# A change to a kernel

A Trainium2 kernel in Tile. Each change is traced through the code before it is run; then its result is given, and at the end why.

## The inputs

From the reference program:

~~~python
D_MODEL = 1024
BATCH = 1
SEQ = 512
DEPTH = 1
CHUNK = 64
CONV_CH = D_MODEL
CONV_WIDTH = 31
SG_WIDTH = D_MODEL
SG_HEADS = 8
SG_HEAD_DIM = SG_WIDTH // SG_HEADS
SG_BLOCK = 128
N_GROUPS = 4
EXPERTS_PER_GROUP = 8
N_EXPERTS = N_GROUPS * EXPERTS_PER_GROUP
TOP_K = 2
D_EXPERT = D_MODEL // 2
EXPERT_BLOCK = 256
IN_COLS = 2 * CONV_CH + 2 * SG_WIDTH + 2 * D_MODEL
EPS = 1e-6
kernel_name = "hybrid_conformer_gmlp_hmoe_block"
_drawn_inputs = setup_inputs
def setup_inputs(seed: int = 0) -> dict:
    key = jax.random.key(seed)
    ks = jax.random.split(key, 28)
    L, D = DEPTH, D_MODEL
    nrm = lambda k, shape, s: jax.random.normal(k, shape, jnp.float32) * s
    return {
        "x": nrm(ks[0], (BATCH, SEQ, D), 1.0),
        "norm_mix_g": 1.0 + nrm(ks[1], (L, D), 0.02),
        "w_in": nrm(ks[2], (L, D, IN_COLS), D ** -0.5),
        "b_in": nrm(ks[3], (L, IN_COLS), 0.02),
        "conv_w": nrm(ks[4], (L, CONV_WIDTH, CONV_CH), CONV_WIDTH ** -0.5),
        "conv_b": nrm(ks[5], (L, CONV_CH), 0.02),
        "conv_ln_g": 1.0 + nrm(ks[6], (L, CONV_CH), 0.02),
        "conv_ln_b": nrm(ks[7], (L, CONV_CH), 0.02),
        "w_conv_out": nrm(ks[8], (L, CONV_CH, D), CONV_CH ** -0.5),
        "b_conv_out": nrm(ks[9], (L, D), 0.02),
        "sg_ln_g": 1.0 + nrm(ks[10], (L, SG_WIDTH), 0.02),
        "sg_ln_b": nrm(ks[11], (L, SG_WIDTH), 0.02),
        "w_sg": nrm(ks[12], (L, SG_HEADS, SG_BLOCK, SG_BLOCK), SG_BLOCK ** -0.5),
        "b_sg": 1.0 + nrm(ks[13], (L, SG_HEADS, SG_BLOCK), 0.02),
        "w_sg_out": nrm(ks[14], (L, SG_WIDTH, D), SG_WIDTH ** -0.5),
        "b_sg_out": nrm(ks[15], (L, D), 0.02),
        "w_out": nrm(ks[16], (L, D, D), D ** -0.5),
        "b_out": nrm(ks[17], (L, D), 0.02),
        "norm_ffn_g": 1.0 + nrm(ks[18], (L, D), 0.02),
        "w_router_group": nrm(ks[19], (L, D, N_GROUPS), D ** -0.5),
        "b_router_group": nrm(ks[20], (L, N_GROUPS), 0.01),
        "w_router_expert": nrm(ks[21], (L, D, N_EXPERTS), D ** -0.5),
        "b_router_expert": nrm(ks[22], (L, N_EXPERTS), 0.01),
        "w_expert_gate": nrm(ks[23], (L, N_EXPERTS, D, D_EXPERT), D ** -0.5),
        "w_expert_up": nrm(ks[24], (L, N_EXPERTS, D, D_EXPERT), D ** -0.5),
        "w_expert_down": nrm(ks[25], (L, N_EXPERTS, D_EXPERT, D), D_EXPERT ** -0.5),
        "norm_final_g": 1.0 + nrm(ks[26], (D,), 0.02),
    }
def setup_inputs(seed=0):
    import zlib
    import numpy as np
    out = dict(_drawn_inputs(seed))
    spreads = {}
    factors = {'conv_ln_g': 17.69,
     'conv_ln_b': 19.413,
     'b_conv_out': 13.057,
     'sg_ln_g': 23.862,
     'sg_ln_b': 22.137,
     'b_sg': 21.276,
     'b_router_group': 34.952,
     'b_router_expert': 23.284,
     'norm_final_g': 7.834,
     'conv_b': 2.85,
     'b_sg_out': 8.0,
     'b_out': 7.282,
     'norm_ffn_g': 6.158}
    for name, (base, spread) in spreads.items():
        noise = np.random.default_rng([zlib.crc32(name.encode()), seed]).standard_normal(out[name].shape)
        drawn = base * np.exp(spread * noise) if base else spread * noise
        out[name] = __import__('jax').numpy.asarray(drawn.astype(out[name].dtype))
    for name, factor in factors.items():
        out[name] = (out[name] * factor).astype(out[name].dtype)
    return out
~~~

## The kernel

This version passes the check below. Parts that the changes do not touch are left out, as marked.

~~~python
from contextlib import ExitStack
import numpy as np
import concourse.bass as bass
import concourse.tile as tile
from concourse import mybir
F32 = mybir.dt.float32
FR = mybir.dt.float32r
I32 = mybir.dt.int32
F16 = mybir.dt.float16
AF = mybir.ActivationFunctionType
ALU = mybir.AluOpType
AX = mybir.AxisListType
PSUM = bass.MemoryType.PSUM
DRAM = bass.MemoryType.DRAM
T, D, NB, KT, H, CW = 512, 1024, 4, 8, 8, 31
NE, NG, EPG, DE = 32, 4, 8, 512
NCH = 36
NS, NBIG, DEEP = 2, 17, 2
ORDER = "sb" * 3 + "sbb" * 6 + "s" * 6
EPS = 1e-6
PAD = CW - 1
BIG = 1.0e30
(V_BA1, V_BA2, V_BU, V_BGB, V_BGA, V_BCO, V_BSO, V_CB, V_CG, V_CBB, V_SG, V_SB) = range(12)
R_GM, R_BV, R_GF, R_BO, R_GN, R_BS, R_BR = (0, 1024, 2048, 3072, 4096, 5120, 6144)
ROWS = 6144 + 36
def pack(x, norm_mix_g, w_in, b_in, conv_w, conv_b, conv_ln_g, conv_ln_b, w_conv_out, b_conv_out,
# ... lines 27 to 32 left out
    def proj(w):
        return w[0].reshape(KT, 128, 8, 128).transpose(2, 1, 0, 3)
    def chunk(t0, t1):
        return np.concatenate([t0, t1], axis=2).reshape(128, 2048)
# ... lines 37 to 49 left out
    cw = a["conv_w"][0].reshape(CW, 8, 128).transpose(2, 1, 0).reshape(128, 8 * CW)
    wr = np.concatenate([a["w_router_group"][0], a["w_router_expert"][0]], axis=1)
    wr = wr.reshape(KT, 128, 36).transpose(1, 0, 2).reshape(128, KT * 36)
    cst = np.concatenate([np.stack(vs).transpose(2, 0, 1).reshape(128, 96), cw, wr], axis=1)
    rows = np.concatenate([a["norm_mix_g"][0], bi[3].reshape(-1), a["norm_ffn_g"][0], a["b_out"][0],
                           a["norm_final_g"], a["b_sg"][0].reshape(-1), a["b_router_group"][0],
                           a["b_router_expert"][0]])[None]
    wsg = a["w_sg"][0].transpose(2, 0, 1).reshape(128, 1024)
    gu = np.stack([a["w_expert_gate"][0], a["w_expert_up"][0]], axis=1).reshape(NE, 2, 2, 4, 128, DE)
    gu = gu.transpose(0, 2, 4, 1, 3, 5).reshape(NE, 2, 128, 4096)
    dn = a["w_expert_down"][0].reshape(NE, 1, 4, 128, D).transpose(0, 1, 3, 2, 4).reshape(NE, 1, 128, 4096)
    wexp = np.concatenate([gu, dn], axis=1)
    return {"x": a["x"][0], "wmix": np.stack(ch), "cst": cst, "rows": rows, "wsg": wsg, "wexp": wexp}
def body(tc, nc, d, out, dbg=None):
    es = ExitStack()
    pe, act, dve, pool, sp = nc.tensor, nc.scalar, nc.vector, nc.gpsimd, nc.sync
    dbg = dbg or {}
    x, wmix, cst, rows, wsg, wexp = (d[k] for k in ("x", "wmix", "cst", "rows", "wsg", "wexp"))
    def mk(name, bufs=1, **k):
        return es.enter_context(tc.tile_pool(name=name, bufs=bufs, **k))
    keep = mk("keep")
    mp, mq = ExitStack(), ExitStack()
    big = mq.enter_context(tc.tile_pool(name="big", bufs=3))
    wsp = mq.enter_context(tc.tile_pool(name="wsp", bufs=3))
    stg = mq.enter_context(tc.tile_pool(name="stg", bufs=2))
    tmp = mp.enter_context(tc.tile_pool(name="tmp", bufs=2, side="right"))
    ddr = mk("ddr", space=DRAM)
    es.enter_context(tc.manual_schedule())
    h2d = ddr.tile([T, D], F32, name="h2d")
    yd = ddr.tile([2 * T, D], F32, name="yd")
    ident = keep.tile([128, 128], F32, name="ident")
    cs = keep.tile([128, 96 + 8 * CW + KT * 36], F32, name="cs")
    eps = keep.tile([128, 1], F32, name="eps")
    vec = lambda v, j: cs[:, v * 8 + j:v * 8 + j + 1]
    cw = lambda j, t: cs[:, 96 + j * CW + t:96 + j * CW + t + 1]
    wr = cs[:, 96 + 8 * CW:].rearrange("p (k c) -> p k c", k=KT)
    def rowb(c0, n):
        return bass.AP(tensor=rows.tensor, offset=rows.offset + c0, ap=[[0, 128], [1, n]])
    def rsqrt(dst, v, tmp, scale=1.0):
        act.activation(dst, v, AF.Sqrt, bias=eps, scale=scale)
        dve.tensor_scalar(tmp, v, scale, EPS, ALU.mult, ALU.add)
        dve.reciprocal(dst, dst)
        dve.scalar_tensor_tensor(tmp, dst, -0.5, tmp, ALU.mult, ALU.mult)
        dve.tensor_tensor(tmp, tmp, dst, ALU.mult)
        dve.scalar_tensor_tensor(dst, tmp, 1.5, dst, ALU.add, ALU.mult)
    ps = mk("ps", 6, space=PSUM)
    ps2 = mk("ps2", 2, space=PSUM)
    def acc():
        return ps.tile([128, 512], F32, name="acc", tag="acc")
    def aux():
        return ps2.tile([128, 512], F32, name="aux", tag="aux")
    F, HI, LO = {}, {}, {}
    def stage(i):
        if i < NCH:
            F[i] = stg.tile([128, 2048], F32, name=f"f{i}", tag="f")
            sp.dma_start(F[i], wmix[i])
    def split_into(i, src, np_, he=None):
        HI[i] = wsp.tile([128, 2048], FR, name=f"hi{i}", tag="hi")
        LO[i] = wsp.tile([128, 2048], FR, name=f"lo{i}", tag="lo")
        if he is None:
            act.activation(HI[i], src, AF.Copy)
        else:
            he.tensor_copy(HI[i], src)
        n = 2048 - np_
# ... lines 114 to 116 left out
        if np_:
            pool.tensor_tensor(LO[i][:, n:], src[:, n:], h[:, n:], ALU.subtract)
    def split(i, np_=1024, he=None):
        if i < NCH:
            split_into(i, F[i], np_, he)
    def w3(i):
        r = lambda t: t.rearrange("p (k c) -> p k c", k=KT)
        return r(HI[i]), r(LO[i])
    xs = big.tile([128, NB, D], F32, name="xs", tag="st")
    gr = tmp.tile([1, D], F32, name="gr", tag="wg", bufs=1)
# ... lines 127 to 135 left out
    vali = keep.tile([128, 8], F32, name="vali")
    slot = keep.tile([128, 128], F32, name="slot")
    i8 = keep.tile([128, 8], F32, name="i8")
    for t_, pat, base, mul in ((vali, [[128, 8]], 1, 1), (slot, [[1, 128]], 0, 0), (i8, [[1, 8]], 0, 0)):
        pool.iota(t_, pattern=pat, base=base, channel_multiplier=mul, allow_small_or_imprecise_dtypes=True)
    dve.tensor_scalar(ident, slot, 1.0, vali[:, 0:1], ALU.add, ALU.is_equal)
    desc = keep.tile([128, NE], F32, name="desc")
    pool.iota(desc, pattern=[[-1, NE]], base=NE, channel_multiplier=0, allow_small_or_imprecise_dtypes=True)
    dve.tensor_scalar(desc, desc, 1.0 / 64, None, ALU.mult)
    kre, kce, hf01 = (keep.tile([128, n], F32, name=q) for q, n in (("kre", NE), ("kce", 2), ("hf01", 1)))
# ... lines 146 to 151 left out
    ones = keep.tile([128, 128], F32, name="ones")
    pool.memset(ones, 1.0)
    gp = [aux(), aux()]
    for hf in range(2):
        pe.matmul(gp[hf], ones[:1], gr[:, hf * 512:hf * 512 + 512], start=True, stop=True)
    tri16 = keep.tile([128, 128], F16, name="tri16")
    ones16 = keep.tile([128, 128], F16, name="ones16")
    ecol = keep.tile([NE, 128], F16, name="ecol")
# ... lines 160 to 162 left out
    st = tmp.tile([128, 3 * NB + 1], F32, name="st1", tag="st1", bufs=1)
    act.activation(st[:, 3 * NB:], eps, AF.Sqrt)
    hT = big.tile([128, 2, KT, T], FR, name="hT", tag="st")
    cv = big.tile([128, 2, KT, T], F32, name="cv", tag="st")
    cA, cY = cv[:, 0], cv[:, 1]
    def evac_hl(hi, lo, p):
        act.activation(hi, p, AF.Copy)
        dve.tensor_tensor(lo, p, hi.bitcast(F32), ALU.subtract)
    def head_a(b):
        sq = tmp.tile([128, D], F32, name="sq", tag="bv", bufs=1)
        act.activation(sq, xs[:, b], AF.Square, accum_out=st[:, b:b + 1])
        rsqrt(st[:, NB + b:NB + b + 1], st[:, b:b + 1], st[:, 2 * NB + b:2 * NB + b + 1], 1.0 / D)
    def head_s(b):
        for hf in range(2):
            xx = xs[:, b, hf * 512:hf * 512 + 512]
            dve.scalar_tensor_tensor(xx, xx, st[:, NB + b:NB + b + 1], gp[hf], ALU.mult, ALU.mult)
    def head_b(b):
        for hf in range(2):
            p = acc()
            for k in range(4):
                kk = hf * 4 + k
                pe.transpose(p[:, k * 128:(k + 1) * 128], xs[:, b, kk * 128:(kk + 1) * 128], ident)
            pv = p.rearrange("p (k t) -> p k t", k=4)
            evac_hl(hT[:, 0, hf * 4:hf * 4 + 4, b * 128:(b + 1) * 128],
                    hT[:, 1, hf * 4:hf * 4 + 4, b * 128:(b + 1) * 128], pv)
# ... lines 188 to 191 left out
    head_s(1)
    split(0, 1024, pool)
    head_b(1)
    head_a(2)
# ... lines 196 to 199 left out
    SC = {}
    brb = keep.tile([128, 36], F32, name="brb")
    gfp = keep.tile([128, 8], F32, name="gfp")
    def spatial_load():
        sp.dma_start(brb, rowb(R_BR, 36))
        sp.dma_start(gfp, bass.AP(tensor=rows.tensor, offset=rows.offset + R_GF, ap=[[1, 128], [128, 8]]))
        dve.tensor_tensor(wr, wr, gfp.unsqueeze(2).to_broadcast([128, KT, 36]), ALU.mult)
        SC["wg"] = tmp.tile([128, H, 128], F32, name="wg", tag="wg", bufs=1)
        sp.dma_start(SC["wg"], wsg.rearrange("p (h q) -> p h q", h=H))
        pool.memset(SC["wg"][64:128, :, 0:64], 0.0)
        SC["bv"] = tmp.tile([128, D], F32, name="bv", tag="bv", bufs=1)
        sp.dma_start(SC["bv"], rowb(R_BV, D))
        SC["TT"] = tmp.tile([128, H, 128], F32, name="TT", tag="TT", bufs=1)
        sp.dma_start(SC["TT"], rowb(R_BS, D).rearrange("p (h q) -> p h q", h=H))
    def spatial():
        wg, TT = SC["wg"], SC["TT"]
        for hf in range(2):
            p = aux()
            pe.matmul(p, ones, wg[:, hf * 4:hf * 4 + 4], start=True, stop=True)
            for k in range(4):
                h = hf * 4 + k
                dve.scalar_tensor_tensor(TT[:, h], p[:, k * 128:(k + 1) * 128], vec(V_SB, h), TT[:, h],
                                         ALU.mult, ALU.add)
    bg, BI = [], [0]
    def run_bg(n):
        for _ in range(n):
            live = [q for q in bg if q]
            if not live:
                return
            i = BI[0] % min(len(live), 2)
            live[i].pop(0)()
            BI[0] += 1
    bgp = []
    def run_bgp(n):
        for _ in range(min(n, len(bgp))):
            bgp.pop(0)()
    def taps_pool(j):
        def tap(s_):
            def f():
                q = tmp.tile([128, T], F32, name="q", tag="sgt")
                t = PAD - s_
                if s_ == 0:
                    act.activation(cY[:, j], cA[:, j], AF.Identity, scale=cw(j, t), bias=vec(V_CB, j))
                else:
                    act.activation(q[:, s_:], cA[:, j, :T - s_], AF.Copy, scale=cw(j, t))
                    pool.tensor_tensor(cY[:, j, s_:], cY[:, j, s_:], q[:, s_:], ALU.add)
            return f
        for t in range(CW):
            bgp.append(tap(t))
    def taps(j):
        def tap(s_):
            def f():
                t = PAD - s_
                if s_ == 0:
                    dve.tensor_scalar(cY[:, j], cA[:, j], cw(j, t), vec(V_CB, j), ALU.mult, ALU.add)
                else:
                    dve.scalar_tensor_tensor(cY[:, j, s_:], cA[:, j, :T - s_], cw(j, t), cY[:, j, s_:],
                                             ALU.mult, ALU.add)
            return f
        bg.append([tap(t) for t in range(CW)])
    def mm_feat(p, hi, lo, mv):
        n = 0
        for k in range(KT):
            for w, m in ((hi, 0), (hi, 1), (lo, 0)):
                pe.matmul(p, w[:, k], mv[:, m, k], start=n == 0, stop=n == 3 * KT - 1)
                n += 1
    def mm_tok(p, hi, lo, mv, b):
        n = 0
        bs = slice(b * 128, (b + 1) * 128)
        for k in range(KT):
            for w, m in ((hi, 0), (lo, 0), (hi, 1)):
                pe.matmul(p[:, :256], mv[:, m, k, bs], w[:, k], start=n == 0, stop=n == 3 * KT - 1)
                n += 1
    def pre(i):
        split(i + 2, 1024 if i < 1 else 2048)
        stage(i + 4)
    def unit_a(i):
        j = i
        hi, lo = w3(i)
        p1, p2 = acc(), acc()
        if i == 0:
            def part(b, n, w, m):
                bs = slice(b * 256, (b + 1) * 256)
                for p, c in ((p1, 0), (p2, 128)):
                    for k in range(KT):
                        pe.matmul(p[:, bs], w[:, k, c:c + 128], hT[:, m, k, bs], start=n + k == 0,
                                  stop=n == 2 and k == KT - 1)
            for b in range(2):
                part(b, 0, hi, 0)
# ... lines 289 to 294 left out
            pre(i)
        else:
            pre(i)
            mm_feat(p1, hi[:, :, :128], lo[:, :, :128], hT)
            mm_feat(p2, hi[:, :, 128:], lo[:, :, 128:], hT)
        run_bg(14)
        run_bgp(5)
        sg = tmp.tile([128, T], F32, name="sg", tag="sg")
        act.activation(sg, p2, AF.Sigmoid, bias=vec(V_BA2, j))
        dve.scalar_tensor_tensor(cA[:, j], p1, vec(V_BA1, j), sg, ALU.add, ALU.mult)
        taps(j) if j > 1 else taps_pool(j)
        if i == 0:
            stage(3)
        if i == 1:
            spatial_load()
        if i == 6:
            spatial()
    V = keep.tile([128, NB, D], F32, name="V", tag="X")
    vst = tmp.tile([128, NB, 2, 6], F32, name="vst", tag="vst", bufs=1)
    vmv = tmp.tile([128, NB, 2], F32, name="vmv", tag="vmv", bufs=1)
    vrs = tmp.tile([128, 2, NB], F32, name="vrs", tag="vrs", bufs=1)
    def unit_v(i):
        c = i - 8
        hi, lo = w3(i)
        pre(i)
        for b in range(NB):
            p = acc()
            mm_tok(p, hi, lo, hT, b)
            run_bg(2)
            run_bgp(1)
            vv = V[:, b, c * 256:(c + 1) * 256]
            dve.tensor_tensor(vv, p[:, :256], SC["bv"][:, c * 256:(c + 1) * 256], ALU.add)
            act.activation(vv, vv, AF.Gelu)
            if c % 2:
                dve.bn_stats(vst[:, b, c // 2], V[:, b, (c // 2) * 512:(c // 2) * 512 + 512])
        if c == 3:
            for b in range(NB):
                dve.bn_aggr(vmv[:, b], vst[:, b])
            rsqrt(vrs[:, 0], vmv[:, :, 1], vrs[:, 1])
            for b in range(NB):
                dve.tensor_scalar(V[:, b], V[:, b], vmv[:, b, 0:1], vrs[:, 0, b:b + 1], ALU.subtract, ALU.mult)
    def evac_s(hl, j, s):
        act.activation(hl[:, 0, j], s, AF.Copy)
        dve.tensor_tensor(hl[:, 1, j], s, hl[:, 0, j].bitcast(F32), ALU.subtract)
    S = {}
    UU = {}
    def unit_u(i):
        hi, lo = w3(i)
        pre(i)
        if i == 12:
            S["s"] = big.tile([128, 2, KT, T], FR, name="sT", tag="st")
        for q in range(2):
# ... lines 347 to 351 left out
            u = tmp.tile([128, T], F32, name="u", tag="sg")
# ... lines 353 to 356 left out
    def unit_s(i):
        for q in range(2):
# ... lines 359 to 363 left out
            s1 = tmp.tile([128, NB, 128], F32, name="s1", tag="s1")
# ... lines 365 to 370 left out
    SG = {}
    def unit_g(i, vb):
        hi, lo = w3(i)
        pre(i)
        for q in range(2):
            j = ((i - 16) % 8 // 2) * 2 + q
            p = acc()
            mm_feat(p, hi[:, :, q * 128:q * 128 + 128], lo[:, :, q * 128:q * 128 + 128], hT)
            if i == 16 and q == 0:
                unit_s(15)
            run_bg(8)
            SG[j] = tmp.tile([128, T], F32, name="sgt", tag="sgt")
            act.activation(SG[j], p, AF.Sigmoid, bias=vec(vb, j))
    def unit_yb(i):
# ... lines 385 to 388 left out
        if i == 17:
            S["mB"] = keep.tile([128, KT, T], F32, name="mB", tag="X")
# ... lines 391 to 396 left out
    def unit_ya(i):
        hi, lo = w3(i)
        pre(i)
        if i == 25:
            S["m"] = big.tile([128, 2, KT, T], FR, name="mT", tag="st")
        for q in range(2):
# ... lines 403 to 405 left out
            m = tmp.tile([128, T], F32, name="m", tag="s1")
# ... lines 407 to 409 left out
    def colsum(src):
        p = aux()
        for k in range(KT):
            g = 32 * (k % 4)
            pe.matmul(p[g:g + 32], ones[:, :32], src[:, k], start=k < 4, stop=k >= 4, skip_group_check=True)
        q = tmp.tile([128, T], F32, name="cs", tag="s1")
        act.activation(q, p, AF.Copy, scale=1.0 / 32)
        return q
    def colsum2(q):
        p = aux()
        pe.matmul(p, ones, q, start=True, stop=True)
        return p
    def conv_ln_mean():
        run_bg(1000)
        run_bgp(100)
        S["q"] = colsum(cY)
    def conv_ln_d():
        p = colsum2(S["q"])
        for k in range(KT):
            dve.scalar_tensor_tensor(cY[:, k], p, -1.0 / D, cY[:, k], ALU.mult, ALU.add)
            act.activation(cA[:, k], cY[:, k], AF.Square)
    def conv_ln_var():
        S["q"] = colsum(cA)
    def conv_ln_z():
        p = colsum2(S["q"])
        r = tmp.tile([128, 2, T], F32, name="crs", tag="bv", bufs=1)
        rsqrt(r[:, 0], p, r[:, 1], 1.0 / D)
        for k in range(KT):
            dve.tensor_tensor(cY[:, k], cY[:, k], r[:, 0], ALU.mult)
            act.activation(cY[:, k], cY[:, k], AF.Silu, bias=vec(V_CBB, k), scale=vec(V_CG, k))
    def conv_ln_out():
        S["y"] = big.tile([128, 2, KT, T], FR, name="yT", tag="st")
        for k in range(KT):
            evac_s(S["y"], k, cY[:, k])
# ... lines 444 to 460 left out
    def dump(name, t):
        if name in dbg:
            sp.dma_start(dbg[name], t)
    mp.close()
    m1 = es.enter_context(tc.tile_pool(name="m1", bufs=1, side="right", reuse_waits="tile"))
    X2 = keep.tile([128, NB, D], F32, name="X2", tag="X")
    rbo = m1.tile([128, D], F32, name="rbo", tag="rbo")
# ... lines 468 to 474 left out
    scr = m1.tile([128, D], F32, name="scr", tag="rbo")
    cused = [0]
    def kt_(shape, name, dt=F32):
        n = int(np.prod(shape)) * (1 if dt == F16 else 2)
        c = cused[0]
        if c + n > 2 * (96 + 8 * CW):
            return keep.tile([128] + shape, dt, name=name)
        cused[0] += n
        v = cs[:, c // 2:(c + n) // 2]
        v = v if dt == F32 else v.bitcast(dt)
        names = "abcd"[:len(shape)]
        return v.rearrange(f"p ({' '.join(names)}) -> p {' '.join(names)}", **dict(zip(names, shape)))
    def bc(t, n):
        return t.unsqueeze(len(t.shape)).to_broadcast(list(t.shape) + [n])
    ss, sr, LG = kt_([NB, 4], "ss"), kt_([3, NB], "sr"), kt_([NB, 36], "LG")
    gmx, V8, rk = kt_([NB], "gmx"), kt_([NB, 8], "V8"), kt_([8], "rk")
    A = kt_([2, NB, NE], "A", F16)
# ... lines 492 to 497 left out
    def out_mm(c, b):
        hi, lo = w3(32 + c)
        p = acc()
        mm_tok(p, hi, lo, S["m"], b)
        xx = X2[:, b, c * 256:(c + 1) * 256]
        dve.tensor_tensor(xx, p[:, :256], xx, ALU.add)
        act.activation(p[:, 256:], xx, AF.Square, accum_out=ss[:, b, c:c + 1])
    xTs = {}
    def out_tr(c, b):
        p = aux()
        for k in range(2):
            pe.transpose(p[:, k * 128:(k + 1) * 128], X2[:, b, (2 * c + k) * 128:(2 * c + k + 1) * 128], ident)
        xTs[c, b] = xT = m1.tile([128, 256], F32, name="x2T", tag=("xh", "xl")[(b + c) % 2])
        act.activation(xT, p[:, :256], AF.Copy)
    def out_logits(c, b):
        xT = xTs[c, b]
        for k in range(2):
            pe.matmul(lgp[:, b * 36:b * 36 + 36], xT[:, k * 128:(k + 1) * 128], wr[:, 2 * c + k],
                      start=(c, b, k) == (0, 0, 0), stop=c == 3 and k == 1, skip_group_check=True)
    def scratch(b):
        o = 512 * (b % 2)
        t = [scr[:, o + q * NE:o + q * NE + NE] for q in range(4)]
        ov = scr[:, o + 128:o + 128 + NE].bitcast(F16).rearrange("p (j e) -> p j e", j=2)
        oh = scr[:, o + 256:o + 384].bitcast(F16).rearrange("p (j e) -> p j e", j=2)
        return t, ov, oh
    def route_norm(b):
        bs = slice(b, b + 1)
        dve.tensor_reduce(sr[:, 0, bs], ss[:, b], AX.X, ALU.add)
        rsqrt(sr[:, 1, bs], sr[:, 0, bs], sr[:, 2, bs], 1.0 / D)
    def route_sel(b):
        bs = slice(b, b + 1)
        t, ov, oh = scratch(b)
# ... lines 530 to 551 left out
    def route_rank(b):
        t, ov, oh = scratch(b)
        p = acc()
        pe.matmul(p[:, :NE], tri16, S16[:, b], start=True, stop=False)
        pe.matmul(p[:, :NE], ones16, P16[:, b], start=False, stop=True)
        for j in range(2):
            r = rk[:, j * NB + b:j * NB + b + 1]
            dve.scalar_tensor_tensor(t[3], A[:, j, b], 1.0, p[:, :NE], ALU.mult, ALU.mult, accum_out=r)
        for j in range(2):
            r = rk[:, j * NB + b:j * NB + b + 1]
            dve.tensor_scalar(oh[:, j], slot, r, None, ALU.is_equal)
    def route_tab(b):
        t, ov, oh = scratch(b)
        for j in range(2):
            pe.matmul(tab[:, :NS], oh[:, j], ov[:, j, :NS], start=b + j == 0, stop=b + j == NB, skip_group_check=True)
            pe.matmul(tabT, ov[:, j], oh[:, j], start=False, stop=b + j == NB, skip_group_check=True)
    def h2_out(b):
        h2[b] = m1.tile([128, D], F32, name=f"h2{b}", tag="ysb", bufs=2)
        act.activation(h2[b], X2[:, b], AF.Copy, scale=sr[:, 1, b:b + 1])
        pool.dma_start(h2d[b * 128:(b + 1) * 128], h2[b])
    steps = [(0, b) for b in range(NB)] + [(c, b) for b in range(NB) for c in (1, 2, 3)]
    pre(32)
    for n, (c, b) in enumerate(steps):
        out_mm(c, b)
        if c == 0 and b == NB - 1:
            split(35, 2048)
        for lag, f in ((1, out_tr), (2, out_logits)):
            if n >= lag:
                f(*steps[n - lag])
        for lag, f in ((1, route_norm), (2, h2_out), (2, route_sel), (4, route_rank), (5, route_tab)):
            if n >= lag and steps[n - lag][0] == 3:
                f(steps[n - lag][1])
    mq.close()
    m2 = es.enter_context(tc.tile_pool(name="m2", bufs=1, reuse_waits="tile"))
    cap = [128] * NS + [min(128, 2 * T // (r - NS + 1)) for r in range(NS, NE)]
    order, bs_, ss_ = list(range(NS)), list(range(NS, NBIG)), list(range(NBIG, NE))
    for c in ORDER:
        order.append((bs_ if c == "b" else ss_).pop(0))
    loads = [(0, 0), (0, 1), (1, 0), (1, 1), (0, 2), (1, 2), (2, 0), (2, 1)]
    for n in range(3, NE):
        loads += [(n, 0), (n, 1), (n - 1, 2)]
    loads.append((NE - 1, 2))
    SLOTS = (0, 1, 4, 5, 8, 6, 7, 2, 3)
    NSLOT = len(SLOTS)
    W, EV, nld = {}, {}, [0]
    def wtile(k):
        return m2.tile([128, 4096], F32, name=f"w{k}", tag=f"w{SLOTS[k % NSLOT]}")
    W0 = {k: wtile(k) for k in sorted(range(NSLOT), key=lambda k: SLOTS[k]) if SLOTS[k] < 8}
    XG = [m2.tile([128, D], F32, name=f"xg{q}", tag=f"xg{q}") for q in range(2)]
    pads = [m2.tile([128, DE], F32, name=f"pad{q}", tag=q) for q in ("sg", "h")]
    for q in ("hh", "hl"):
        m2.tile([128, DE], F32, name=f"room{q}", tag=q)
    W0.update({k: wtile(k) for k in range(NSLOT) if SLOTS[k] == 8})
    inflight = []
    after = mybir.DependencyInfo(mybir.DependencyClass.Sync, mybir.DependencyReason.DATA)
    def throttle(ins):
        inflight.append(ins)
        if len(inflight) > DEEP:
            tc.add_manual_dep(ins.ins, inflight[-1 - DEEP].ins.name, after, reason="loads in turn")
    def piece():
        k = nld[0]
        if k >= len(loads):
            return
        nld[0] += 1
        n, q = loads[k]
        W[n, q] = W0.pop(k) if k in W0 else wtile(k)
        r = order[n]
        if r < NS:
            throttle(sp.dma_start(W[n, q], wexp[r, q]))
            return
        if r not in EV:
            EV[r] = nc.values_load(eid[0:1, r:r + 1], engines=(mybir.EngineType.SP,), min_val=0, max_val=NE - 1,
                                   skip_runtime_bounds_check_because="an expert's number")
        throttle(sp.dma_start(W[n, q], wexp[bass.ds(EV[r], 1), q].rearrange("o p c -> p (o c)")))
    for _ in range(6):
        piece()
    out_tr(*steps[-1])
    out_logits(*steps[-2])
    route_norm(NB - 1)
    out_logits(*steps[-1])
    h2_out(NB - 1)
    route_rank(NB - 2)
    route_tab(NB - 2)
    for q in range(2):
        pool.memset(XG[q], 0.0)
    route_sel(NB - 1)
    route_rank(NB - 1)
    route_tab(NB - 1)
    fill = [0, 0]
    def sm(shape):
        n = int(np.prod(shape))
        q = 0 if fill[0] + n <= DE else 1
        v = pads[q][:, fill[q]:fill[q] + n]
        fill[q] += n
        if len(shape) > 1:
            names = "abcd"[:len(shape)]
            v = v.rearrange(f"p ({' '.join(names)}) -> p {' '.join(names)}", **dict(zip(names, shape)))
        return v
    def slots(p, n, gi_, si_):
        tb = sm([3, n])
        dve.tensor_scalar(tb[:, 0], p, 0.0, 8192.0, ALU.is_equal, ALU.mult)
        dve.scalar_tensor_tensor(tb[:, 1], p, -1.0, tb[:, 0], ALU.add, ALU.add)
        dve.tensor_scalar(tb[:, 2], tb[:, 1], float(T), -float(T), ALU.is_ge, ALU.mult)
        dve.tensor_tensor(gi_, tb[:, 1], tb[:, 2], ALU.add)
        if si_ is not None:
            dve.tensor_copy(si_, tb[:, 1])
        return tb[:, 1]
    gi, si = kt_([NE], "gi", I32), kt_([NE], "si", I32)
    eid = kt_([NE], "eid", I32)
    def gather(n):
        if n >= NE:
            return
        r = order[n]
        m = cap[r]
        pool.indirect_dma_start(out=XG[n % len(XG)][:m], out_offset=None, in_=h2d,
                                in_offset=bass.IndirectOffsetOnAxis(ap=gi[:m, r:r + 1], axis=0),
                                bounds_check=T - 1, oob_is_err=False)
    slots(tab[:, :NS], NS, gi[:, :NS], si[:, :NS])
    gather(0)
    gather(1)
    pc = acc()
    pe.matmul(pc[:, :NE], ones16, P16[:, NB - 1], start=True, stop=False)
    pe.matmul(pc[:, :NE], ones16, S16[:, NB - 1], start=False, stop=True)
    pe.matmul(pc[:NE, 64:65], P16[:, NB - 1], ones16[:, :1], start=False, stop=False, skip_group_check=True)
    pe.matmul(pc[:NE, 64:65], S16[:, NB - 1], ones16[:, :1], start=False, stop=True, skip_group_check=True)
    krow, kcol, kr = sm([NE]), sm([1]), sm([1])
    dve.tensor_tensor(krow, pc[:, :NE], kre, ALU.add)
    dve.tensor_tensor(kcol[:NE], pc[:NE, 64:65], kce[:NE, 0:1], ALU.add)
    kg = sm([NE])
    dve.scalar_tensor_tensor(kg[:NE], krow[:NE], kcol[:NE], ones[:NE, :NE], ALU.is_gt, ALU.mult, accum_out=kr[:NE])
    Pm = sm([NE // 2]).bitcast(F16)[:NE]
    dve.tensor_scalar(Pm, slot[:NE, :NE], kr[:NE], None, ALU.is_equal)
    pq = acc()
    pe.matmul(pq[:, :NE], ecol, Pm, start=True, stop=True)
    dve.tensor_scalar(eid, pq[:, :NE], -1.0, None, ALU.add)
    tT = sm([2, 64]).rearrange("p a b -> p (a b)").bitcast(F16).rearrange("p (q s) -> p q s", q=2)[:NE]
    act.activation(tT[:, 0], tabT, AF.Copy)
    for q in range(2):
        dve.tensor_copy(tT[:, 1, q * 64:q * 64 + 64], tabT[:, :64])
    pt = acc()
    pe.matmul(pt[:, :NBIG], tT[:, 0], Pm[:, :NBIG], start=True, stop=True)
    pe.matmul(pt[:, NBIG:NE], tT[:, 1], Pm[:, NBIG:], start=True, stop=True)
    tb1 = slots(pt[:, NS:NE], NE - NS, gi[:, NS:], None)
    dve.tensor_copy(si[:, NS:NBIG], tb1[:, :NBIG - NS])
    dve.tensor_scalar(si[:, NBIG:], tb1[:, NBIG - NS:], 2.0, hf01, ALU.mult, ALU.add)
    mx, over = kt_([1], "mx"), kt_([1], "over", I32)
    dve.tensor_reduce(mx, pc[:, :NE], AX.X, ALU.max)
    dve.tensor_scalar(over, mx, 128.0, None, ALU.is_gt)
    XG += [m1.tile([128, D], F32, name=f"xg{2 + q}", tag=t) for q, t in enumerate(("gfb", "rbo"))]
    for q in (2, 3):
        pool.memset(XG[q], 0.0)
        gather(q)
    E, XT = {}, {}
    def x_tr(n):
        if n >= NE:
            return
        m = 128 if order[n] < NBIG else 64
        xg = XG[n % len(XG)]
        XT[n] = xT = m1.tile([128, KT, m], F32, name="xT", tag=("xh", "xl")[n % 2])
        nb = m * KT // 512
        kb = KT // nb
        for hf in range(nb):
            p = aux()
            for k in range(kb):
                kk = hf * kb + k
                pe.transpose(p[:, k * m:(k + 1) * m], xg[:m, kk * 128:(kk + 1) * 128], ident[:m, :m])
            pv = p.rearrange("p (k t) -> p k t", k=kb)
            ks = slice(hf * kb, hf * kb + kb)
            dve.tensor_tensor(xT[:, ks], pv, bc(gfp[:, ks], m), ALU.mult)
        gather(n + len(XG))
    def up(n, c):
        small = order[n] >= NBIG
        if c == 0:
            E[n] = {}
            p = acc()
            E[n]["g"], E[n]["u"] = (p[64:128], p[:64]) if small else (p, acc())
        w = W[n, c].rearrange("p (q k f) -> p q k f", q=2, k=4)
        for kk in range(4):
            kt = c * 4 + kk
            for q in range(2):
                pe.matmul(E[n]["gu"[q]], XT[n][:, kt], w[:, q, kk], start=kt == 0, stop=kt == KT - 1,
                          skip_group_check=True)
    def glu(n):
        m = 128 if order[n] < NBIG else 64
        s_ = m2.tile([128, DE], F32, name="sg", tag="sg")[:m]
        act.activation(s_, E[n]["g"], AF.Silu)
        E[n]["h"] = h = m2.tile([128, DE], F32, name="h", tag="h")[:m]
        dve.tensor_tensor(h, s_, E[n]["u"], ALU.mult)
    def h_tr(n):
        m = 128 if order[n] < NBIG else 64
        p = acc()
        for k in range(4):
            pe.transpose(p[:, k * m:(k + 1) * m], E[n]["h"][:, k * 128:(k + 1) * 128], ident[:m, :m])
        hh = m2.tile([128, 4, m], F32, name="hh", tag="hh")
        act.activation(hh, p[:, :4 * m].rearrange("p (k t) -> p k t", k=4), AF.Copy)
        E[n]["hT"] = hh
    ydh = yd.rearrange("t (h c) -> (t h) c", h=2)
    def down(n):
        small = order[n] >= NBIG
        p = acc()
        y = [p[:64], p[64:]] if small else [p, acc()]
        w = W[n, 2].rearrange("p (k f) -> p k f", k=4)
        for kt in range(4):
            for hf in range(2):
                pe.matmul(y[hf], E[n]["hT"][:, kt], w[:, kt, hf * 512:hf * 512 + 512], start=kt == 0, stop=kt == 3,
                          skip_group_check=True)
        ysb = m1.tile([128, 512 if small else D], F32, name="ysb", tag="ysb", bufs=2)
        if small:
            dve.tensor_copy(ysb, p)
        else:
            act.activation(ysb[:, :512], y[0], AF.Copy)
            dve.tensor_copy(ysb[:, 512:], y[1])
        r = order[n]
        m = 128 if small else cap[r]
        pool.indirect_dma_start(out=ydh if small else yd,
                                out_offset=bass.IndirectOffsetOnAxis(ap=si[:m, r:r + 1], axis=0),
                                in_=ysb[:m], in_offset=None, bounds_check=(4 if small else 2) * T - 1, oob_is_err=False)
    for _ in range(NSLOT - 6):
        piece()
    x_tr(0)
    for n in range(NE):
        for c in range(2):
            up(n, c)
            piece()
        glu(n)
        x_tr(n + 1)
        if n:
            down(n - 1)
            piece()
        h_tr(n)
    down(NE - 1)
    def overflow():
        fill[:] = [0, 0]
        pads[:] = [m2.tile([128, DE], F32, name=f"opad{q}", tag=q) for q in ("sg", "h")]
        pn = acc()
        for b in range(NB):
            pe.matmul(pn[:NE, :128], S16[:, b], ones16, start=b == 0, stop=b == NB - 1)
        n16 = m2.tile([128, 2, 128], F16, name="n16", tag="hl")
        nv = n16[:NE, 0]
        dve.tensor_scalar(nv, pn[:NE, :128], 128.0, None, ALU.is_gt)
        for c in (256.0, 384.0):
            dve.scalar_tensor_tensor(nv, pn[:NE, :128], c, nv, ALU.is_gt, ALU.add)
        pb = acc()
        pe.matmul(pb[:, :NE + 1], nv, tri16[:NE, :NE + 1], start=True, stop=True)
        base = sm([NE + 1])
        dve.tensor_copy(base, pb[:, :NE + 1])
        rb, rm, ob, t8 = sm([8]), sm([8]), sm([8]), sm([8])
        dve.tensor_scalar(rb, rk, 128.0, None, ALU.is_ge)
        for c in (256.0, 384.0):
            dve.scalar_tensor_tensor(rb, rk, c, rb, ALU.is_ge, ALU.add)
        dve.scalar_tensor_tensor(rm, rb, -128.0, rk, ALU.mult, ALU.add)
        Aq = A.rearrange("p j b e -> p (j b) e")
        pa = sm([8, NE])
        dve.tensor_tensor(pa, Aq, base[:, :NE].unsqueeze(1).to_broadcast([128, 8, NE]), ALU.mult)
        dve.tensor_reduce(ob, pa, AX.X, ALU.add)
        dve.scalar_tensor_tensor(ob, rb, -1.0, ob, ALU.add, ALU.add)
        dve.tensor_scalar(t8, rb, 0.0, -1000.0, ALU.is_equal, ALU.mult)
        dve.tensor_tensor(ob, ob, t8, ALU.add)
        oh2 = m2.tile([128, 8, 128], F16, name="oh2", tag="hh")
        dve.tensor_tensor(oh2, slot.unsqueeze(1).to_broadcast([128, 8, 128]), bc(rm, 128), ALU.is_equal)
        ov2 = n16[:, 1, :64].rearrange("p (q i) -> p q i", q=8)
        o2 = sm([8, 8])
        dve.tensor_tensor(o2, i8.unsqueeze(1).to_broadcast([128, 8, 8]), bc(ob, 8), ALU.is_equal)
        dve.tensor_tensor(ov2, o2, bc(vali, 8), ALU.mult)
        p2 = acc()
        for q in range(8):
            pe.matmul(p2[:, :8], oh2[:, q], ov2[:, q], start=q == 0, stop=q == 7)
        gi2, si2 = kt_([8], "gi2", I32), kt_([8], "si2", I32)
# ... lines 820 to 830 left out
        NR = NE * 384
        def wload(t, q, i):
            pool.indirect_dma_start(out=t, out_offset=None, in_=wrows,
                                    in_offset=bass.IndirectOffsetOnAxis(ap=wi[:, q, i:i + 1], axis=0),
                                    bounds_check=NR - 1, oob_is_err=False)
        for i in range(7):
            wp = [m2.tile([128, 4096], F32, name=f"wo{q}", tag=f"w{3 * (i % 3) + q}") for q in range(3)]
# ... lines 838 to 840 left out
            pool.indirect_dma_start(out=xg, out_offset=None, in_=h2d,
                                    in_offset=bass.IndirectOffsetOnAxis(ap=gi2[:, i:i + 1], axis=0),
                                    bounds_check=T - 1, oob_is_err=False)
            xT = m1.tile([128, KT, 128], F32, name="xTo", tag="xh")
            for hf in range(2):
                p = aux()
                for k in range(4):
                    kk = hf * 4 + k
                    pe.transpose(p[:, k * 128:(k + 1) * 128], xg[:, kk * 128:(kk + 1) * 128], ident)
                ks = slice(hf * 4, hf * 4 + 4)
                dve.tensor_tensor(xT[:, ks], p.rearrange("p (k t) -> p k t", k=4), bc(gfp[:, ks], 128), ALU.mult)
            pg = [acc(), acc()]
            for q in range(2):
                for k in range(KT):
                    wv = wp[k // 4].rearrange("p (q k f) -> p q k f", q=2, k=4)
                    pe.matmul(pg[q], xT[:, k], wv[:, q, k % 4], start=k == 0, stop=k == KT - 1)
            h = m2.tile([128, DE], F32, name="ho", tag="h")
            act.activation(h, pg[0], AF.Silu)
            dve.tensor_tensor(h, h, pg[1], ALU.mult)
            p = acc()
            for k in range(4):
                pe.transpose(p[:, k * 128:(k + 1) * 128], h[:, k * 128:(k + 1) * 128], ident)
            hT_ = m2.tile([128, 4, 128], F32, name="hTo", tag="hh")
            dve.tensor_copy(hT_.rearrange("p k t -> p (k t)"), p)
            ysb = m1.tile([128, D], F32, name="yso", tag="ysb", bufs=2)
            wv = wp[2].rearrange("p (k f) -> p k f", k=4)
            for hf in range(2):
                y = acc()
                for k in range(4):
                    pe.matmul(y, hT_[:, k], wv[:, k, hf * 512:hf * 512 + 512], start=k == 0, stop=k == 3)
                act.activation(ysb[:, hf * 512:hf * 512 + 512], y, AF.Copy)
            pool.indirect_dma_start(out=yd, out_offset=bass.IndirectOffsetOnAxis(ap=si2[:, i:i + 1], axis=0),
                                    in_=ysb, in_offset=None, bounds_check=2 * T - 1, oob_is_err=False)
    rv = nc.values_load(over[0:1, 0:1], min_val=0, max_val=1, skip_runtime_bounds_check_because="a flag")
    with tc.If(rv > 0):
        overflow()
    wt = kt_([4, NB], "wt")
    ge, gs = kt_([NB, NG], "ge"), kt_([NB], "gs")
    dve.tensor_tensor(ge, LG[:, :, :NG], bc(gmx, NG), ALU.subtract)
    act.activation(ge, ge, AF.Exp)
    dve.tensor_reduce(gs, ge, AX.X, ALU.add)
    dve.reciprocal(gs, gs)
    dve.tensor_tensor(wt[:, 0], V8[:, :, 1], V8[:, :, 0], ALU.subtract)
    act.activation(wt[:, 0], wt[:, 0], AF.Exp)
    dve.tensor_scalar(wt[:, 1], wt[:, 0], 1.0, None, ALU.add)
    dve.reciprocal(wt[:, 1], wt[:, 1])
    dve.tensor_tensor(wt[:, 2], wt[:, 1], gs, ALU.mult)
    dve.tensor_tensor(wt[:, 3], wt[:, 2], wt[:, 0], ALU.mult)
    gnb = m2.tile([128, D], F32, name="gnb", tag="w2")
    sp.dma_start(gnb, rowb(R_GN, D))
    Y = [m2.tile([128, NB, D], F32, name=f"Y{j}", tag=f"w{j}") for j in range(2)]
    for b in range(NB):
        for j in range(2):
            sp.dma_start(Y[j][:, b], yd[j * T + b * 128:j * T + (b + 1) * 128])
    fs = kt_([3, NB], "fs")
    for b in range(NB):
        for j in range(2):
            dve.scalar_tensor_tensor(X2[:, b], Y[j][:, b], wt[:, 2 + j, b:b + 1], X2[:, b], ALU.mult, ALU.add)
        act.activation(Y[0][:, b], X2[:, b], AF.Square, accum_out=fs[:, 0, b:b + 1])
        rsqrt(fs[:, 1, b:b + 1], fs[:, 0, b:b + 1], fs[:, 2, b:b + 1], 1.0 / D)
        dve.scalar_tensor_tensor(X2[:, b], X2[:, b], fs[:, 1, b:b + 1], gnb, ALU.mult, ALU.mult)
        act.dma_start(out[b * 128:(b + 1) * 128], X2[:, b])
    es.close()
def build(tc, nc, d, o, **k):
    body(tc, nc, d, o["out"], dbg=o)
def kernel(**inputs):
    import concourse.bacc as bacc
    from concourse.bass_utils import run_bass_kernel_spmd
    arrays = {k: np.ascontiguousarray(v) for k, v in pack(**inputs).items()}
    nc = bacc.Bacc("TRN2", target_bir_lowering=False, num_devices=1)
    d = {k: nc.dram_tensor(f"in_{k}", v.shape, mybir.dt.from_np(v.dtype), kind="ExternalInput").ap()
         for k, v in arrays.items()}
    out = nc.dram_tensor("out", [T, D], F32, kind="ExternalOutput").ap()
    with tile.TileContext(nc) as tc:
        body(tc, nc, d, out)
    r = run_bass_kernel_spmd(nc, [{f"in_{k}": v for k, v in arrays.items()}], core_ids=[0])
    return r.results[0]["out"].reshape(1, T, D)
~~~

## The check

Each version is built for the chip and then run in the instruction-level simulator with its race detector on. The run must end, and the outputs must be finite and agree with the reference within bounds. A version can fail by a data race, a semaphore race, a deadlock, NaN or inf, wrong values, a read of memory that it has not written, or a refusal by the build. The simulator fills memory that was never written with NaN and refuses most reads of bytes that still belong to an earlier tile. Tile gives a tile its slot at its first write; tiles of one tag take their slots in the order in which the code first writes them, while other ready work may be reordered; a deadlock over slots is found when the kernel is built. The race detector takes semaphore waits and drains, with what follows from them, as order. Queue order serves between TensorE's matmuls and transposes, except in the row-tile case below; on another engine it does not order a compute instruction's write after an earlier compute instruction's read, whatever the distance. It also counts as data races, when nothing orders them, two engines on one PSUM bank and 32-partition quadrant, reads included; two matmuls from different row tiles of one tiling mode into one bank and quadrant; and two Pool instructions in which different Q7 cores both read or both write the same 16 partitions, the cores being counted from each operand's start partition. A wait on an engine's compute instruction covers its earlier compute instructions. Most reads of SBUF or PSUM bytes last written under another tensor's name are refused, padding included.

## Change 1, to the kernel above

~~~diff
--- before.py
+++ after.py
@@ -77,6 +77,7 @@
     es.enter_context(tc.manual_schedule())
     h2d = ddr.tile([T, D], F32, name="h2d")
     yd = ddr.tile([2 * T, D], F32, name="yd")
+    yo = ddr.tile([2 * T, D], F32, name="yo")
     ident = keep.tile([128, 128], F32, name="ident")
     cs = keep.tile([128, 96 + 8 * CW + KT * 36], F32, name="cs")
     eps = keep.tile([128, 1], F32, name="eps")
@@ -220,6 +221,8 @@
                 h = hf * 4 + k
                 dve.scalar_tensor_tensor(TT[:, h], p[:, k * 128:(k + 1) * 128], vec(V_SB, h), TT[:, h],
                                          ALU.mult, ALU.add)
+    def zero_rows(t, z):
+        sp.dma_start(t.rearrange("(p r) (h c) -> p (r h) c", p=128, h=2), z.unsqueeze(1).to_broadcast([128, 16, DE]))
     bg, BI = [], [0]
     def run_bg(n):
         for _ in range(n):
@@ -307,6 +310,10 @@
             stage(3)
         if i == 1:
             spatial_load()
+        if i == 3:
+            z = tmp.tile([128, DE], F32, name="z", tag="s1")
+            pool.memset(z, 0.0)
+            zero_rows(yd, z)
         if i == 6:
             spatial()
     V = keep.tile([128, NB, D], F32, name="V", tag="X")
@@ -590,7 +597,7 @@
     loads = [(0, 0), (0, 1), (1, 0), (1, 1), (0, 2), (1, 2), (2, 0), (2, 1)]
     for n in range(3, NE):
         loads += [(n, 0), (n, 1), (n - 1, 2)]
-    loads.append((NE - 1, 2))
+    loads = loads[:-5] + [("late", 0)] + loads[-5:] + [("Y", 0), ("Y", 1), (NE - 1, 2)]
     SLOTS = (0, 1, 4, 5, 8, 6, 7, 2, 3)
     NSLOT = len(SLOTS)
     W, EV, nld = {}, {}, [0]
@@ -602,7 +609,7 @@
     for q in ("hh", "hl"):
         m2.tile([128, DE], F32, name=f"room{q}", tag=q)
     W0.update({k: wtile(k) for k in range(NSLOT) if SLOTS[k] == 8})
-    inflight = []
+    inflight, scattered = [], []
     after = mybir.DependencyInfo(mybir.DependencyClass.Sync, mybir.DependencyReason.DATA)
     def throttle(ins):
         inflight.append(ins)
@@ -610,11 +617,18 @@
             tc.add_manual_dep(ins.ins, inflight[-1 - DEEP].ins.name, after, reason="loads in turn")
     def piece():
         k = nld[0]
-        if k >= len(loads):
+        if k >= len(loads) or (loads[k][0] == "Y" and not scattered):
             return
         nld[0] += 1
         n, q = loads[k]
         W[n, q] = W0.pop(k) if k in W0 else wtile(k)
+        if n == "late":
+            late()
+            return
+        if n == "Y":
+            Y = W[n, q].rearrange("p (b c) -> p b c", b=NB)
+            sp.dma_start(Y, yd[q * T:q * T + T].rearrange("(b p) c -> p b c", p=128))
+            return
         r = order[n]
         if r < NS:
             throttle(sp.dma_start(W[n, q], wexp[r, q]))
@@ -622,7 +636,10 @@
         if r not in EV:
             EV[r] = nc.values_load(eid[0:1, r:r + 1], engines=(mybir.EngineType.SP,), min_val=0, max_val=NE - 1,
                                    skip_runtime_bounds_check_because="an expert's number")
-        throttle(sp.dma_start(W[n, q], wexp[bass.ds(EV[r], 1), q].rearrange("o p c -> p (o c)")))
+        parts = 2 if (n, q) == (NE - 1, 2) else 1
+        for z in range(parts):
+            zs = slice(z * 4096 // parts, (z + 1) * 4096 // parts)
+            throttle(sp.dma_start(W[n, q][:, zs], wexp[bass.ds(EV[r], 1), q, :, zs].rearrange("o p c -> p (o c)")))
     for _ in range(6):
         piece()
     out_tr(*steps[-1])
@@ -694,6 +711,10 @@
     tb1 = slots(pt[:, NS:NE], NE - NS, gi[:, NS:], None)
     dve.tensor_copy(si[:, NS:NBIG], tb1[:, :NBIG - NS])
     dve.tensor_scalar(si[:, NBIG:], tb1[:, NBIG - NS:], 2.0, hf01, ALU.mult, ALU.add)
+    sv = kt_([2, 2], "sv")
+    for q in range(2):
+        dve.tensor_scalar(sv[:, q, 0:1], tb1[:, order[NE - 2 + q] - NS:order[NE - 2 + q] - NS + 1], 1.0, None, ALU.mult)
+        dve.tensor_scalar(sv[:, q, 1:2], sv[:, q, 0:1], -float(T), None, ALU.add)
     mx, over = kt_([1], "mx"), kt_([1], "over", I32)
     dve.tensor_reduce(mx, pc[:, :NE], AX.X, ALU.max)
     dve.tensor_scalar(over, mx, 128.0, None, ALU.is_gt)
@@ -761,11 +782,64 @@
         else:
             act.activation(ysb[:, :512], y[0], AF.Copy)
             dve.tensor_copy(ysb[:, 512:], y[1])
+        if n >= NE - 2:
+            E[n]["y"] = ysb
+            return
         r = order[n]
         m = 128 if small else cap[r]
         pool.indirect_dma_start(out=ydh if small else yd,
                                 out_offset=bass.IndirectOffsetOnAxis(ap=si[:m, r:r + 1], axis=0),
                                 in_=ysb[:m], in_offset=None, bounds_check=(4 if small else 2) * T - 1, oob_is_err=False)
+    wt = kt_([4, NB], "wt")
+    ge, gs = kt_([NB, NG], "ge"), kt_([NB], "gs")
+    dve.tensor_tensor(ge, LG[:, :, :NG], bc(gmx, NG), ALU.subtract)
+    act.activation(ge, ge, AF.Exp)
+    dve.tensor_reduce(gs, ge, AX.X, ALU.add)
+    dve.reciprocal(gs, gs)
+    dve.tensor_tensor(wt[:, 0], V8[:, :, 1], V8[:, :, 0], ALU.subtract)
+    act.activation(wt[:, 0], wt[:, 0], AF.Exp)
+    dve.tensor_scalar(wt[:, 1], wt[:, 0], 1.0, None, ALU.add)
+    dve.reciprocal(wt[:, 1], wt[:, 1])
+    dve.tensor_tensor(wt[:, 2], wt[:, 1], gs, ALU.mult)
+    dve.tensor_tensor(wt[:, 3], wt[:, 2], wt[:, 0], ALU.mult)
+    fs = kt_([3, NB], "fs")
+    LT = {}
+    def late():
+        t = W["late", 0]
+        LT["gnb"] = t[:, :D]
+        sp.dma_start(LT["gnb"], rowb(R_GN, D))
+        LT["oh"] = t[:, D:2 * D].rearrange("p (q t) -> p q t", q=2)
+        LT["wr"] = t[:, 2 * D:3 * D].rearrange("p (j t) -> p j t", j=2)
+        LT["io"], LT["tm"] = t[:, 3 * D:3 * D + T], t[:, 3 * D + T:]
+        pool.iota(LT["io"], pattern=[[1, T]], base=0, channel_multiplier=0, allow_small_or_imprecise_dtypes=True)
+    def late_rows(j):
+        p = aux()
+        for b in range(NB):
+            dg = LT["tm"][:, b * 128:b * 128 + 128]
+            dve.tensor_scalar(dg, ident, wt[:, 2 + j, b:b + 1], None, ALU.mult)
+            pe.matmul(p[:, b * 128:b * 128 + 128], ones, dg, start=True, stop=True)
+        act.activation(LT["wr"][:, j], p, AF.Copy)
+    def late_oh(q):
+        oh = LT["oh"][:, q]
+        dve.scalar_tensor_tensor(oh, LT["io"], sv[:, q, 0:1], LT["wr"][:, 0], ALU.is_equal, ALU.mult)
+        dve.scalar_tensor_tensor(LT["tm"], LT["io"], sv[:, q, 1:2], LT["wr"][:, 1], ALU.is_equal, ALU.mult)
+        dve.tensor_tensor(oh, oh, LT["tm"], ALU.add)
+    def late_add(n, b):
+        oh = LT["oh"][:, n - NE + 2]
+        for hf in range(2):
+            p, h = acc(), slice(hf * 64, hf * 64 + 64)
+            pe.matmul(p, oh[h, b * 128:b * 128 + 128], E[n]["y"][h], start=True, stop=True)
+            xx = X2[:, b, hf * 512:hf * 512 + 512]
+            dve.tensor_tensor(xx, xx, p, ALU.add)
+    def y_add(Y, b):
+        for j in range(2):
+            yv = Y[j].rearrange("p (b c) -> p b c", b=NB)[:, b]
+            dve.scalar_tensor_tensor(X2[:, b], yv, wt[:, 2 + j, b:b + 1], X2[:, b], ALU.mult, ALU.add)
+    def finish(O, b):
+        act.activation(O[:, b], X2[:, b], AF.Square, accum_out=fs[:, 0, b:b + 1])
+        rsqrt(fs[:, 1, b:b + 1], fs[:, 0, b:b + 1], fs[:, 2, b:b + 1], 1.0 / D)
+        dve.scalar_tensor_tensor(O[:, b], X2[:, b], fs[:, 1, b:b + 1], LT["gnb"], ALU.mult, ALU.mult)
+        sp.dma_start(out[b * 128:(b + 1) * 128], O[:, b])
     for _ in range(NSLOT - 6):
         piece()
     x_tr(0)
@@ -777,10 +851,31 @@
         x_tr(n + 1)
         if n:
             down(n - 1)
+            if n == NE - 2:
+                scattered.append(True)
+                piece()
+                piece()
             piece()
         h_tr(n)
+        if n in (NE - 4, NE - 3):
+            late_rows(n - NE + 4)
+        if n == NE - 2:
+            late_oh(0)
+            late_oh(1)
+    Y = [W["Y", j] for j in range(2)]
+    for b in range(NB):
+        y_add(Y, b)
+    for b in range(NB):
+        late_add(NE - 2, b)
     down(NE - 1)
+    O = wtile(nld[0] + 1).rearrange("p (b c) -> p b c", b=NB)
+    for b in range(NB):
+        late_add(NE - 1, b)
+        finish(O, b)
     def overflow():
+        z = m2.tile([128, DE], F32, name="z", tag="w0")
+        pool.memset(z, 0.0)
+        zero_rows(yo, z)
         fill[:] = [0, 0]
         pads[:] = [m2.tile([128, DE], F32, name=f"opad{q}", tag=q) for q in ("sg", "h")]
         pn = acc()
@@ -869,37 +964,21 @@
                 for k in range(4):
                     pe.matmul(y, hT_[:, k], wv[:, k, hf * 512:hf * 512 + 512], start=k == 0, stop=k == 3)
                 act.activation(ysb[:, hf * 512:hf * 512 + 512], y, AF.Copy)
-            pool.indirect_dma_start(out=yd, out_offset=bass.IndirectOffsetOnAxis(ap=si2[:, i:i + 1], axis=0),
+            pool.indirect_dma_start(out=yo, out_offset=bass.IndirectOffsetOnAxis(ap=si2[:, i:i + 1], axis=0),
                                     in_=ysb, in_offset=None, bounds_check=2 * T - 1, oob_is_err=False)
+        Yo = [m2.tile([128, 4096], F32, name=f"yo{j}", tag=f"w{j}") for j in range(2)]
+        Oo = m2.tile([128, 4096], F32, name="oo", tag="w2").rearrange("p (b c) -> p b c", b=NB)
+        gno = m2.tile([128, D], F32, name="gno", tag="w3")
+        LT["gnb"] = gno
+        sp.dma_start(gno, rowb(R_GN, D))
+        for j in range(2):
+            sp.dma_start(Yo[j].rearrange("p (b c) -> p b c", b=NB), yo[j * T:j * T + T].rearrange("(b p) c -> p b c", p=128))
+        for b in range(NB):
+            y_add(Yo, b)
+            finish(Oo, b)
     rv = nc.values_load(over[0:1, 0:1], min_val=0, max_val=1, skip_runtime_bounds_check_because="a flag")
     with tc.If(rv > 0):
         overflow()
-    wt = kt_([4, NB], "wt")
-    ge, gs = kt_([NB, NG], "ge"), kt_([NB], "gs")
-    dve.tensor_tensor(ge, LG[:, :, :NG], bc(gmx, NG), ALU.subtract)
-    act.activation(ge, ge, AF.Exp)
-    dve.tensor_reduce(gs, ge, AX.X, ALU.add)
-    dve.reciprocal(gs, gs)
-    dve.tensor_tensor(wt[:, 0], V8[:, :, 1], V8[:, :, 0], ALU.subtract)
-    act.activation(wt[:, 0], wt[:, 0], AF.Exp)
-    dve.tensor_scalar(wt[:, 1], wt[:, 0], 1.0, None, ALU.add)
-    dve.reciprocal(wt[:, 1], wt[:, 1])
-    dve.tensor_tensor(wt[:, 2], wt[:, 1], gs, ALU.mult)
-    dve.tensor_tensor(wt[:, 3], wt[:, 2], wt[:, 0], ALU.mult)
-    gnb = m2.tile([128, D], F32, name="gnb", tag="w2")
-    sp.dma_start(gnb, rowb(R_GN, D))
-    Y = [m2.tile([128, NB, D], F32, name=f"Y{j}", tag=f"w{j}") for j in range(2)]
-    for b in range(NB):
-        for j in range(2):
-            sp.dma_start(Y[j][:, b], yd[j * T + b * 128:j * T + (b + 1) * 128])
-    fs = kt_([3, NB], "fs")
-    for b in range(NB):
-        for j in range(2):
-            dve.scalar_tensor_tensor(X2[:, b], Y[j][:, b], wt[:, 2 + j, b:b + 1], X2[:, b], ALU.mult, ALU.add)
-        act.activation(Y[0][:, b], X2[:, b], AF.Square, accum_out=fs[:, 0, b:b + 1])
-        rsqrt(fs[:, 1, b:b + 1], fs[:, 0, b:b + 1], fs[:, 2, b:b + 1], 1.0 / D)
-        dve.scalar_tensor_tensor(X2[:, b], X2[:, b], fs[:, 1, b:b + 1], gnb, ALU.mult, ALU.mult)
-        act.dma_start(out[b * 128:(b + 1) * 128], X2[:, b])
     es.close()
 def build(tc, nc, d, o, **k):
     body(tc, nc, d, o["out"], dbg=o)
~~~

### Trace

1. Hunks in order.
- `yo`: new DRAM tile [1024, 1024].
- `zero_rows`: SP DMA of `z` broadcast to [128, 16, 512].
- `unit_a`, `i == 3`: `z` in tag "s1", Pool memset, zeroes `yd`.
- `loads`: gains "late", "Y"0, "Y"1; tags w0..w8.
- `piece`: holds "Y" until `scattered`; the last weight loads in two halves.
- `sv`: [2, 2] from `tb1`.
- `down`: experts 30 and 31 keep `ysb` and do not scatter.
- `wt`, `ge`, `gs`, `fs` moved ahead of the loop; new `late*`, `y_add`, `finish`; tags "aux", "acc".
- Loop and tail: new calls, `O` tile.
- `overflow`: `z` in "w0", scatter to `yo`, `Yo`, `Oo`, `gno`.
- Old tail removed.

2. Zeroing. `yd` as p=128, r=8, h=2 gives [128, 16, 512]; (r h) merges because the r step 1024 is twice the h step 512. The source repeats with step 0 and every destination element is named once. Tag "s1" already holds [128, 512] fp32, so `tmp` does not grow. Rows never scattered now read 0.

3. The `loads` list. Before the edit line it has 8 + 29·3 = 95 entries. `loads[-5:]` is (30,1), (29,2), (31,0), (31,1), (30,2). New indices: 89 = (30,0), 90 late, 91 (30,1), 92 (29,2), 93 (31,0), 94 (31,1), 95 (30,2), 96 Y0, 97 Y1, 98 (31,2). With `SLOTS[k % 9]` the tags are 90→w0, 91→w1, 92→w4, 93→w5, 94→w8, 95→w6, 96→w7, 97→w2, 98→w3.

4. Counting pieces. Nine are issued before the loop. Trip 0 issues k=9, 10; trip n issues 3n+8, 3n+9, 3n+10. Is each slot's previous reader emitted first? Trip 1: k=11 replaces k=2, (1,0), after `up(1,0)`; k=13 replaces k=4, (0,2), after `down(0)`. This part of the list is unchanged up to k=89.
- Trip 27: k=89, 90, 91. k=90 replaces 81 = (27,1), just read by `up(27,1)`; k=91 replaces 82 = (26,2), read by `down(26)`.
- Trip 28: k=92, 93, 94 replace (28,0), (28,1), (27,2), each after its reader.
- Trip 29: k=95 replaces 86 = (29,0); the other two calls meet "Y" with `scattered` empty and return.
- Trip 30: two calls return; after `down(29)` come 96, 97, 98, replacing (29,1), (28,2), (30,0), all read by then.

Every weight is loaded before use: (30,2) at trip 29, (31,2) at trip 30. `O = wtile(100)` takes `SLOTS[1]` = w1, last held by (30,1), which `up(30,1)` has read. The Y loads follow `down(29)`, the last scatter into `yd`. No slot cycle arises.

5. The "ysb" tag, bufs=2. `down(30)` and `down(31)` each hold one slot until `late_add`. `down(30)` replaces expert 28's tile and `down(31)` expert 29's, both released by their scatters. `overflow` takes new tiles only after `late_add(31, 3)`.

6. `sv`. ORDER has 3+6+6 = 15 "s" and ends in six of them, so `order[30]`=30 and `order[31]`=31, both small. Columns 28 and 29 of `tb1` [128, 30] are in range. For small ranks `tT[:, 1]` duplicates slots 0..63 in both halves, so partition p holds the row of slot p mod 64, matching `y = [p[:64], p[64:]]`. An empty slot gives 8191, which matches no iota value in 0..511, nor does 8191−512. `tb1` lies in `pads` (tags "sg", "h"), and the `sv` reads come before `glu(0)` takes those tags. `kt_` either slices the dead front of `cs` or falls back to a few bytes in `keep`.

7. The late tile. It is [128, 4096]: `gnb` 0..1023, `oh` 1024..2047, `wr` 2048..3071, `io` 3072..3583, `tm` 3584..4095. `late()` runs in trip 27; `late_rows(0)` and `late_rows(1)` run at n=28 and 29, and `late_oh` at n=30. Each range is written before it is read: `dg` fills `tm`, the ScalarE copy fills `wr`, iota fills `io`. In `late_rows`, `ones.T @ diag(wt)` puts token t's weight in column t on all partitions; the four `start=True` matmuls use disjoint columns of one bank with K=128 and nothing accumulates. All operands of `late_oh` start at partition 0.

8. `late_add`, the row tiles. For hf=0 both operands start at partition 0, for hf=1 both at partition 64, K=64, M=128, N=512. These are different row tiles, and the Trainium skill, page "PSUM — Partial Sum Buffer", says two row tiles must not write one bank and quadrant at once. Within a call each hf takes its own `acc()`, so the banks differ. Can a reused bank be hit from another row tile unordered? With 6 slots a tile is reused only after its VectorE `tensor_tensor` read, and that read waits on the earlier matmul by semaphore. The new matmul waits on that read, so the chain is made of waits. Expert 31's `h_tr` and `down` tiles are likewise read by ScalarE or VectorE before release. The add has one PSUM input.

9. NaN through the one-hot. The matmul multiplies all 64 rows of `ysb`, zero weights included, so empty slots must be finite. `cap[31]` = 1024//30 = 34 and `cap[30]` = 1024//29 = 35, so the gather fills at most that many rows of `XG`. The rest holds the memset zeros or earlier `h2d` rows, all finite, and the expert output on them is finite. The old scatter already read all 128 rows of `ysb`. `tb1` rows beyond the expert's count are 8191, weight 0.

10. Values. For tokens of experts 30 and 31 `yd` is 0 and the contribution comes from `oh`, which is `wt[:,2]` for rows below 512 and `wt[:,3]` for rows above. `finish` writes Square junk to `O[:, b]`, then the normalised result, and leaves `X2` unnormalised, which `overflow` needs.

11. `overflow`. `b_router_group` is scaled to about 0.35, so the branch may run. Overflowed rows are 0 in `yd`, so the first pass adds nothing for them; `yo` is zeroed, scattered, then added once. `z` in "w0" replaces the late tile after its last read in `finish`; `wp` for i=0 takes w0 after the zero DMA. `Yo` (w0, w1), `Oo` (w2) and `gno` (w3) follow the `wp` tiles of i=6 and i=4 in code order. `LT["gnb"]` is rebound to `gno` before `finish`. `out` is written twice; SP queue order does not order two DMAs, per the Trainium skill, page "DMA: Bandwidth & Descriptors". The second write depends on a chain from `z`; Tile tracks write-after-write per access and the `If` block is scheduled as a unit. Whether that covers an external tensor is not printed. Lines 820–830 and 838–840 are left out.

12. Removed tail. Its `yd` reads moved into `piece`, its `out` stores moved from ACT to SP, and no manual wait went with it. Space: all new large tiles fit existing 16 KiB tags.

13. Weighing. No certain fault turns up. The riskiest new access is the pair of row-tile matmuls in `late_add`, closed by `p, h = acc(), slice(...)`, a fresh bank per half. The possible faults are a DRAM race on the double write of `out`, then a build refusal over tags carried into the `If`. The forecast is a pass.

Verdict before the run: it passes the check (chance of passing: 70 in 100).

### Result

The version passed the check.

## Why change 1 passed

A near version deadlocked:

~~~text
DeadlockException: Deadlock detected!
Tile w98_5935 (needed by I-5936, InstDMACopy from kernel.py::642) is waiting for a slot of tag 'w3' of pool 'm2' (bufs=1); all of that tag's slots are held by w89_5694.
If the tiles on a line above must be live at the same time, raise bufs= for their tag or give some of them another tag.
  line 993, in kernel: with tile.TileContext(nc) as tc:
~~~

From that version to this one:

~~~diff
--- before.py
+++ after.py
@@ -598,5 +598,5 @@
     for n in range(3, NE):
         loads += [(n, 0), (n, 1), (n - 1, 2)]
-    loads = loads[:-6] + [("late", 0)] + loads[-6:] + [("Y", 0), ("Y", 1), (NE - 1, 2)]
+    loads = loads[:-5] + [("late", 0)] + loads[-5:] + [("Y", 0), ("Y", 1), (NE - 1, 2)]
     SLOTS = (0, 1, 4, 5, 8, 6, 7, 2, 3)
     NSLOT = len(SLOTS)
~~~

The tightest place is the slot rotation `SLOTS[k % NSLOT]` with bufs=1: piece k takes the tag of piece k−9, so its load waits for all readers of k−9, and none of them may depend on piece k. By the Tile rule, a tile gets its slot at its first write and the holder frees it after its last access, read or write.

In this version `loads[:-5] + [("late", 0)] + loads[-5:]` puts the late tile at k=90, tag w0. No piece reaches k=99; w0 is next taken by `z` in `overflow`, after the four `finish(O, b)` calls of the main path. Piece 98, `(NE - 1, 2)`, takes w3 from k=89 = (30,0), already read by `up(30, 0)`.

The near version's `loads[:-6]` makes the late tile k=89, and `SLOTS[8]` = 3 is the tag of k=98 too. The message names this pair: `w98_5935` waits for tag 'w3', held by `w89_5694`. The late tile stays live through `late_add` and `finish`. The rest of the cycle is from the code: `late_add(NE - 1, b)` reads the late tile's `oh` together with the output of `down(NE - 1)`, which needs `W[31, 2]`, piece 98. The build finds the cycle, so no program results.

On a chip. No chip run of this version is shown, and a pass in the simulator leaves that open.

The trace in hindsight. Steps 3 and 4 decided it: the late tile in w0, piece 98 in w3 after (30,0).

Step 4's "unchanged up to k=89" holds on a recount: the list before and after the change is the same through k=89 = (30,0).

The late tile's own lifetime against k+9 was implied, not stated. Step 11 rested on left-out lines and a guess about tracking `out`. The result settles the build doubt over tags in the `If`. It settles the double write of `out` only if `overflow` ran, which no run shows.

To carry over. When a long-lived tile is inserted into a rotation of single-slot tags, compute which later piece takes the same tag and check that none of the long-lived tile's readers depends on that piece.
